# A change to a kernel

A Trainium2 kernel in raw Bass. Each change is traced through the code before it is run; then its result is given, and at the end why.

## The inputs

From the reference program:

~~~python
D_MODEL = 1024
BATCH = 1
SEQ = 256
DEPTH = 2
DEC_BATCH = 1
DEC_SEQ = 256
PAST_LEN = 128
GRID_W = 64
Q_BLOCK = 128
ROPE_THETA = 10000.0
EPS = 1e-6
N_HEADS_A = 8
N_KV_HEADS_A = 2
HEAD_DIM_A = 64
N_HEADS_B = 8
QK_NOPE_DIM = 64
QK_ROPE_DIM = 32
V_DIM_B = 64
Q_LORA = 256
KV_LORA = 128
WIDTH_A = N_HEADS_A * HEAD_DIM_A
WIDTH_B = N_HEADS_B * V_DIM_B
D_MIX = WIDTH_A + WIDTH_B
KV_WIDTH_A = N_KV_HEADS_A * HEAD_DIM_A
D_IN = WIDTH_A + 2 * KV_WIDTH_A + Q_LORA + KV_LORA + QK_ROPE_DIM
D_FF = 2816
CONV_W = 3
N_MOD = 6
kernel_name = "hybrid_gqa_mla_convffn_encoder"
_drawn_inputs = setup_inputs
def setup_inputs(seed: int = 0) -> dict:
    key = jax.random.key(seed)
    ks = jax.random.split(key, 24)
    f32 = jnp.float32
    def nrm(k, shape, scale):
        return jax.random.normal(k, shape, f32) * scale
    def gain(k, shape):
        return 1.0 + 0.02 * jax.random.normal(k, shape, f32)
    return {
        "x_prompt": nrm(ks[0], (BATCH, SEQ, D_MODEL), 1.0),
        "x_sample": nrm(ks[1], (DEC_BATCH, DEC_SEQ, D_MODEL), 1.0),
        "c_prompt": nrm(ks[2], (BATCH, D_MODEL), 1.0),
        "c_sample": nrm(ks[3], (DEC_BATCH, D_MODEL), 1.0),
        "w_ada": nrm(ks[4], (DEPTH, D_MODEL, N_MOD * D_MODEL), 0.02),
        "b_ada": nrm(ks[5], (DEPTH, N_MOD * D_MODEL), 0.01),
        "g_attn": gain(ks[6], (DEPTH, D_MODEL)),
        "w_in": nrm(ks[7], (DEPTH, D_MODEL, D_IN), D_MODEL ** -0.5),
        "g_q_a": gain(ks[8], (DEPTH, HEAD_DIM_A)),
        "g_k_a": gain(ks[9], (DEPTH, HEAD_DIM_A)),
        "g_cq": gain(ks[10], (DEPTH, Q_LORA)),
        "w_uq": nrm(ks[11], (DEPTH, Q_LORA, N_HEADS_B * (QK_NOPE_DIM + QK_ROPE_DIM)), Q_LORA ** -0.5),
        "g_ckv": gain(ks[12], (DEPTH, KV_LORA)),
        "w_ukv": nrm(ks[13], (DEPTH, KV_LORA, N_HEADS_B * (QK_NOPE_DIM + V_DIM_B)), KV_LORA ** -0.5),
        "g_out_a": gain(ks[14], (DEPTH, WIDTH_A)),
        "g_out_b": gain(ks[15], (DEPTH, WIDTH_B)),
        "w_o": nrm(ks[16], (DEPTH, D_MIX, D_MODEL), D_MIX ** -0.5),
        "g_ffn": gain(ks[17], (DEPTH, D_MODEL)),
        "w_up": nrm(ks[18], (DEPTH, D_MODEL, 2 * D_FF), D_MODEL ** -0.5),
        "conv_w": nrm(ks[19], (DEPTH, CONV_W, 2 * D_FF), CONV_W ** -0.5),
        "conv_b": nrm(ks[20], (DEPTH, 2 * D_FF), 0.01),
        "w_down": nrm(ks[21], (DEPTH, D_FF, D_MODEL), D_FF ** -0.5),
        "g_final": gain(ks[22], (D_MODEL,)),
    }
def setup_inputs(seed=0):
    import zlib
    import numpy as np
    out = dict(_drawn_inputs(seed))
    spreads = {}
    factors = {'g_attn': 8.0,
     'g_q_a': 8.0,
     'g_k_a': 8.0,
     'g_cq': 8.0,
     'g_ckv': 6.842,
     'g_out_a': 7.082,
     'g_out_b': 7.209,
     'g_ffn': 5.532,
     'conv_b': 8.0,
     'g_final': 2.821}
    for name, (base, spread) in spreads.items():
        noise = np.random.default_rng([zlib.crc32(name.encode()), seed]).standard_normal(out[name].shape)
        drawn = base * np.exp(spread * noise) if base else spread * noise
        out[name] = __import__('jax').numpy.asarray(drawn.astype(out[name].dtype))
    for name, factor in factors.items():
        out[name] = (out[name] * factor).astype(out[name].dtype)
    return out
~~~

## The kernel

This version passes the check below. Parts that the changes do not touch are left out, as marked.

~~~python
from contextlib import ExitStack
import concourse.bass as bass
import numpy as np
from concourse import mybir
F32 = mybir.dt.float32
F32R = mybir.dt.float32r
ALU = mybir.AluOpType
ACT = mybir.ActivationFunctionType
AX_X = mybir.AxisListType.X
P = 128
D_MODEL = 1024
DEPTH = 2
SEQ = 256
NSEQ = 2
T = NSEQ * SEQ
TT = T // P
KD = D_MODEL // P
# ... lines 18 to 30 left out
N_MOD = 6
# ... lines 32 to 38 left out
CHUNKS = [(C_Q, HEADS * HD, 2), (C_CQ, Q_LORA + KV_LORA + ROT, 2), (C_K, 2 * KV_HEADS * HD, 4)]
S_CHUNK = [0, KD // 2, KD]
LAT_BANK = (2, 3, 2)
SLOT = 1024
RING = 4
GROUPS = [8, 8, 6]
S_IN = 0
S_UQ = S_IN + 10
S_UKV = S_UQ + 2
S_WO = S_UKV + 1
S_FFN = S_WO + KD
# ... lines 50 to 55 left out
SLOTS = _at
assert sum(GROUPS) == FT
# ... lines 58 to 63 left out
PC_CW = PC_BADA + N_MOD * KD
PC_CB = PC_CW + 3 * 2 * FT
NPC = PC_CB + 2 * FT
SHIFT_A, SCALE_A, GATE_A, SHIFT_F, SCALE_F, GATE_F = range(N_MOD)
PAIRS = [("a", s, (p, p + 4)) for s in range(NSEQ) for p in range(4)]
PAIRS += [("b", s, (h, h + 1)) for s in range(NSEQ) for h in range(0, HEADS, 2)]
NP = len(PAIRS)
NA = NP // 2
def pair_tile(j):
    group, _, heads = PAIRS[j]
    return heads[0] if group == "a" else KD // 2 + heads[0] // 2
N_EVENTS = 3 * KD // 2
# ... lines 76 to 102 stand in the diff
ADA_TAKES = {key: n for key, _, n in ADA_PLAN}
ADA_SLOT_AT = [0] * KD + [at for _, at, n in ADA_PLAN for _ in range(n)]
N_ADA = KD * len(ORDER)
assert len(ADA_SLOT_AT) == N_ADA, len(ADA_SLOT_AT)
AHEAD = 2 * RING
def behind(k):
    at = ADA_SLOT_AT[k - ADA_RING]
    if k < KD + ADA_RING:
        return RING + k - KD
    attention = at - at % SLOTS + S_WO - 1
    return min(at + AHEAD, attention + RING + 1) if at <= attention else at + AHEAD
ADA_BEHIND = [behind(k) for k in range(KD, N_ADA)]
ADA_BEHIND = [max(ADA_BEHIND[:k + 1]) for k in range(len(ADA_BEHIND))]
assert ADA_BEHIND[-1] < DEPTH * SLOTS
def plan_banks(L, count):
    use = {}
    def take(key, bank):
        use[key] = (bank, count[bank])
# ... lines 121 to 154 left out
def encoder_kernel(nc, x_t, x_rows, c_t, c_rows, w_slots, shift_slots, ada_slots, params, g_qk, g_fin, tables, q_table, ident_d, y_t):
    ctx = ExitStack()
    with ctx:
        base = [16512]
        def sem(name):
            return ctx.enter_context(nc.semaphore(name))
# ... lines 161 to 176 left out
        ada_raw = put("ada_raw", [P, 4, SLOT])
        c_all = put("c_all", [P, NSEQ, SLOT])
        ada_prod = put("ada_prod", [P, SLOT])
# ... lines 180 to 187 left out
        cact = put("cact", [P, KD, NSEQ])
# ... lines 189 to 192 left out
        ident = put("ident", [P, P])
# ... lines 194 to 203 left out
        rinv = put("rinv", [P, NP, 4])
        va = put("va", [P, TT, KV_HEADS, HD])
        tq = put("tq", [P, SEQ])
        scale1 = put("scale1", [P, KD])
        part = put("part", [P, 2, KD, NSEQ])
        unread = put("unread", [P, 6 * DEPTH + 1])
        assert base[0] <= nc.sbuf_usable_end, base[0]
# ... lines 211 to 221 left out
        prob = put("prob", [P, 2, 4, SEQ], at=at_att)
# ... lines 223 to 229 left out
        shift0 = put("shift0", [P, KD, SLOT], at=at_act)
# ... lines 231 to 233 left out
        x_tok = put("x_tok", [P, TT, D_MODEL], at=at_proj)
        c_row = put("c_row", [P, D_MODEL], at=at_h)[0:NSEQ, :]
# ... lines 236 to 241 stand in the diff
        ps = ctx.enter_context(nc.psum_tensor("ps", [P, 8, 512], F32))
        def qk_stat(r, h0, nh):
# ... lines 244 to 274 left out
        hi_done = sem("hi_done")
        split_done = sem("split_done")
# ... lines 277 to 282 stand in the diff
        full = [sem(f"bank_full{b}") for b in range(8)]
        free = [sem(f"bank_free{b}") for b in range(8)]
# ... lines 285 to 306 left out
        qt_ready = sem("qt_ready")
# ... lines 308 to 311 left out
        s_full = sem("s_full")
        pt_full = sem("pt_full")
# ... lines 314 to 322 stand in the diff
        group_root = sem("group_root")
        on_ready = sem("on_ready")
# ... lines 325 to 340 left out
        def wait_full(eng, L, key, plus=0):
            eng.wait_ge(full[bank(key)], n_use(L, key) + 1 + plus)
        def wait_free(eng, L, key, plus=0):
# ... lines 344 to 356 left out
        block = ctx.enter_context(nc.Block())
        N_LOADS = 1
# ... lines 359 to 366 stand in the diff
                sp.dma_start(w_raw[:, j, :], w_slots[n]).then_inc(raw_landed[j], 16)
            def load_shift(k):
                sp.dma_start(shift0[:, k, :], shift_slots[k]).then_inc(shift0_landed[k], 16)
            def load_x(q):
                sp.dma_start(x[:, 2 * q:2 * q + 2, :], x_t[:, 2 * q:2 * q + 2, :]).then_inc(x_landed[q], 16)
            def load_rows(t):
                sp.dma_start(x_tok[:, t, :], x_rows[:, t, :]).then_inc(rows_landed[t], 16)
            sp.dma_start(cact[:], c_t).then_inc(c_landed, 16)
            sp.dma_start(c_row, c_rows).then_inc(c_landed, 16)
            sp.dma_start(ident[:], ident_d).then_inc(ident_landed, 16)
            load_ada(0, 0)
            sp.dma_start(par[:, 0, 0:PC_FIRST], params[:, 0, 0:PC_FIRST]).then_inc(par_first_landed, 16)
# ... lines 379 to 403 left out
            sp.dma_start(gqk[:], g_qk).then_inc(tables_landed, 16)
            sp.dma_start(tab[:], tables).then_inc(tables_landed, 16)
            sp.dma_start(tq[:], q_table).then_inc(q_table_landed, 16)
            load_x(3)
            load_shift(7)
            sp.dma_start(par[:, 0, PC_FIRST:], params[:, 0, PC_FIRST:]).then_inc(par_landed, 16)
            sp.dma_start(par[:, 1, :], params[:, 1, :]).then_inc(par_landed, 16)
            sp.dma_start(gfin[:], g_fin).then_inc(loaded, 16)
# ... lines 412 to 417 left out
            for s, k0, k1 in stores:
                c = slice(s * SEQ, (s + 1) * SEQ)
                sp.wait_ge(y_done, KD * s + k1)
                sp.dma_start(y_t[:, k0:k1, c], x[:, k0:k1, c]).then_inc(stored, 16)
            sp.wait_ge(stored, 16 * len(stores))
        @block.gpsimd
        def _(pool):
# ... lines 425 to 450 left out
            def head_tables(L):
                if L == 0:
                    pool.wait_ge(tables_landed, 32)
                    nc.gpsimd.tensor_scalar(gqk[:, :, 0, :], gqk[:, :, 0, :], HD ** -0.5, None, ALU.mult)
# ... lines 455 to 457 left out
                for w in range(2):
                    g = gqk[:, L, w:w + 1, :]
                    nc.gpsimd.tensor_tensor(cg(L)[:, w], cos_a, g.broadcast_to([P, 2, HD]), ALU.mult)
                    for f in range(2):
                        nc.gpsimd.tensor_tensor(quarter(sg_t(L)[:, w], f), quarter(sin_a, f),
                                                quarter(g, 1 - f).broadcast_to([P, 2, 2, HD // 4]), ALU.mult)
                nc.gpsimd.drain()
                pool.sem_inc(tables_ready, 1)
            for L in range(DEPTH):
                if L == 0:
                    for n in range(RING):
                        lo_slot(n, n)
                    head_tables(0)
# ... lines 471 to 483 stand in the diff
                    total = (ssum if group == "a" else ssq_b)[:, c]
                    pool.wait_ge(o_done, NP * L + j + 1)
                    if k % 4 == 0:
                        nc.gpsimd.tensor_tensor(total, o_t[:, k, c], o_t[:, k, c], ALU.mult)
                    else:
                        nc.gpsimd.tensor_tensor(o_sq[:, 0, :], o_t[:, k, c], o_t[:, k, c], ALU.mult)
                        nc.gpsimd.drain()
                        nc.gpsimd.tensor_tensor(total, total, o_sq[:, 0, :], ALU.add)
# ... lines 492 to 499 stand in the diff
                        n = L * SLOTS + S_WO + 1 + (i - 2) // 4
                        lo_quarter(n % RING, n, (i - 2) % 4)
                lo_slots(L * SLOTS + S_WO + 4, L * SLOTS + SLOTS)
        @block.tensor
        def _(pe):
            mm = nc.tensor.matmul
            pe.sem_inc(slot_free, RING - 1)
            def slot(L, s):
                pe.wait_ge(split_done, L * SLOTS + s + 1)
                return (L * SLOTS + s) % RING
            def product(out, stat, mov, first, last, release=0):
                hh = mm(out, stat[0], mov[0], start=first, stop=False)
                hl = mm(out, stat[0], mov[1], start=False, stop=False)
# ... lines 513 to 516 left out
                return mm(out, stat[1], mov[0], start=False, stop=last)
            def norm_sums(n, s):
                pe.wait_ge(ssum_ready, 2 * (n - 1) + s + 1)
                for t in range(2):
                    last = mm(ps[:, 6 + s, SEQ + t:SEQ + t + 1], ssum[:, (2 * s + t) * P:(2 * s + t + 1) * P], ones[:, 0:1],
# ... lines 522 to 620 left out
            for L in range(DEPTH):
                if L == 0:
# ... lines 623 to 627 left out
                    pe.wait_ge(c_rows_ready, NSEQ)
                def part(c, j, k, t, out, first, last, release=0):
                    _, width, n = CHUNKS[c]
# ... lines 631 to 700 left out
                for n in range(HEADS):
# ... lines 702 to 704 left out
                    for k in range(2):
                        at = (n % 4 * 2 + k) * P
                        last = product(ps[:, bank(key), :], [r[:, j, at:at + P] for r in (w_hi, w_lo)],
                                       [r[:, k, :] for r in (ct_hi, ct_lo)], k == 0, k == 1,
                                       {0: 2, 4: 1}.get(n, 0) * int(k == 0))
# ... lines 710 to 722 left out
                def expand_keys(p):
                    j = (L * SLOTS + S_UKV) % RING
# ... lines 725 to 727 left out
                            [r[:, j, p * P:p * P + P] for r in (w_hi, w_lo)], [latent(r, 2) for r in range(2)],
                            True, True).then_inc(full[bank(key)], 1)
# ... lines 730 to 735 stand in the diff
                    for q in range(2):
                        last = nc.tensor.transpose(ps[:, QT_BANK, q * P:q * P + P],
                                                   proj[:, 2 * s + q, C_Q + heads[0] * P:C_Q + heads[0] * P + P], ident[:])
                    last.then_inc(qt_full, 1)
                def scores(j):
                    group, s, heads = PAIRS[j]
                    c = slice(s * SEQ, (s + 1) * SEQ)
                    if group == "a":
                        pe.wait_ge(qt_ready, NA * L + j + 1)
                    if j == 0:
                        pe.wait_ge(ka_ready, L + 1)
                        for b, key in enumerate((("kv", 0), "krt")):
                            pe.wait_ge(free[b], n_use(L, key) + 1)
                    elif j == 1:
                        pe.wait_ge(ct_ready, 3 * L + 3)
                    else:
                        pe.wait_ge(exp_ready, 4 * (NP * L + j - 1))
                    if j == NA:
                        pe.wait_ge(krt_ready, L + 1)
                    for q in range(2):
                        if group == "a":
                            parts = [(q_t[:, j % 2, q * P:q * P + P], ka_t[:, c])]
                        else:
                            p, at = heads[0] // 2, s * SEQ + q * P
                            parts = [(qn[:, p, at:at + P], kn[:, p, c]), (qr[:, p, at:at + P], kr_t[:, c])]
                        for n, (st, mv) in enumerate(parts):
                            for u in range(2):
                                r = slice(64 * u, 64 * u + 64)
                                last = mm(ps[:, S_BANK[j % 2] + u, q * SEQ:(q + 1) * SEQ], st[r], mv[r], start=n == 0,
                                          stop=n == len(parts) - 1)
                    last.then_inc(s_full, 1)
                def prob_transposes(j):
                    if j == 0:
# ... lines 769 to 780 stand in the diff
                                if j == 0 and u + q + k == 0:
                                    last.then_inc(slot_free, 1)
                    last.then_inc(pt_full, 1)
                def outputs(j):
                    group, s, heads = PAIRS[j]
                    if j == 0:
# ... lines 787 to 792 stand in the diff
                            v = va[:, 2 * s + k, u, :] if group == "a" else vb[:, 2 * s + k, heads[u], :]
                            last = mm(ps[64 * u:64 * u + 64, O_BANK, 0:SEQ], v, prob_t[:, j % 2, u, k, :],
                                      start=(k == 0), stop=(k == 1))
                    last.then_inc(o_full, 1)
                def group_sums(n):
                    pe.wait_ge(o_summed, (NP - 1) * L + (NA, NA + 4, NP - 1)[n])
                    if n == 0:
                        pe.wait_ge(qt_ready, NA * (L + 1))
                        total = ssum[:]
                    else:
                        pe.wait_ge(on_ready, N_EVENTS * L + KD // 2)
                        total = ssq_b[:, (n - 1) * SEQ:n * SEQ]
                    last = mm(sum_view(n), ones[:], total, start=True, stop=n < 2)
                    if n == 2:
# ... lines 807 to 820 stand in the diff
                        expand_keys(0)
                    if i == 1:
                        expand_keys(1)
                        expand_keys(2)
                    if i == 2:
# ... lines 826 to 839 stand in the diff
                group_sums(2)
                for m in range(2, TAIL):
# ... lines 842 to 845 left out
                for g, n in enumerate(GROUPS):
                    peeled = 0
                    if g == 0:
                        peeled = 1
                        def up_part(s, i, half, k, release):
                            c = slice(s * SEQ, (s + 1) * SEQ)
                            key = ("up", 0, i, half)
                            j = (L * SLOTS + S_UP[0] + 2 * i + half) % RING
# ... lines 854 to 876 left out
                    with pe.Fori(peeled, n // 2) as it:
                        for e in range(2):
                            for half in range(2):
                                key = ("up", g, e, half)
                                pe.wait_ge(split_done, 4 * it + (L * SLOTS + S_UP[g] + 2 * e + half + 1))
# ... lines 882 to 898 left out
        def _(act):
# ... lines 900 to 909 left out
            def make_h(n, s, k0, k1):
# ... lines 911 to 913 left out
                if k0 == 0:
                    act.wait_ge(mod_ready, max(ADA_NUMBER[(L, sc)], ADA_NUMBER[(L, sh)]) + 1)
# ... lines 916 to 950 left out
            def hi_slot(j, n, landed):
                act.wait_ge(slot_free, n + 1)
                act.wait_ge(raw_landed[j], landed)
                nc.scalar.copy(w_hi[:, j, :], w_raw[:, j, :]).then_inc(hi_done, 1)
# ... lines 955 to 958 left out
            def group_roots(L, n):
                act.wait_ge(group_sum, 3 * L + n + 1)
                A(sum_view(n), sum_view(n), ACT.Sqrt, bias=eps[:], scale=1.0 / 512).then_inc(group_root, 1)
            def output_hi(L, e):
                k, c, hi, _ = event(e)
                act.wait_ge(on_ready, N_EVENTS * L + e + 1)
                nc.scalar.copy(hi, o_t[:, k, c]).then_inc(on_hi_ready, 1)
            act.wait_ge(c_landed, 32)
            A(c_row, c_row, ACT.Silu).then_inc(row_ready, 1)
            A(cact[:], cact[:], ACT.Silu).then_inc(c_ready, 1)
# ... lines 969 to 1004 left out
            for L in range(DEPTH):
                for s in range(4 if L > 0 else 5, 7):
                    split_hi(L, s)
                def root_of_heads(b):
                    _, h0, nh = QK_BLOCKS[b]
# ... lines 1010 to 1062 left out
                nc.scalar.copy(kr_t[:], ps[:, bank("krt"), :])
# ... lines 1064 to 1066 left out
                split_hi(L, S_WO + 1)
                def take_values(t):
                    key = ("val", t)
                    wait_full(act, L, key)
                    nc.scalar.copy(vb[:, t].rearrange("p h d -> p (h d)"), ps[:, bank(key), :]).then_inc(free[bank(key)], 1)
                def take_transposes(j):
# ... lines 1073 to 1075 left out
                    nc.scalar.copy(prob_t[:, j % 2, :, :, :],
# ... lines 1077 to 1080 left out
                for i in range(NP + 2):
# ... lines 1082 to 1084 left out
                        take_transposes(i - 2)
                    if i < NP:
                        act.wait_ge(max_ready, NP * L + i + 1)
# ... lines 1088 to 1093 stand in the diff
                        split_hi(L, S_WO + 3)
                    if i == NA + 4:
                        group_roots(L, 0)
                    if NA + 5 <= i < NA + 9:
# ... lines 1098 to 1104 stand in the diff
                for e in range(KD, N_EVENTS):
                    output_hi(L, e)
                for e in range(N_UPD - 4):
                    square(2 * L + 1, e)
                    if e < TAIL:
                        split_hi(L, S_WO + 4 + e)
                norm(2 * L + 1, L, S_WO + KD)
                split_hi(L, S_UP[0] + 4)
                prepare(ACT.Silu)
                for g, n in enumerate(GROUPS):
                    first = sum(GROUPS[:g])
                    with act.Fori(0, n // 2) as it:
                        for e in range(2):
# ... lines 1118 to 1128 left out
                            nc.scalar.copy(a_hi[:, bass.ds(2 * it + e, 1), :], af[:, e:e + 1, :]).then_inc(a_hi_ready, 1)
                            for half in range(2):
                                n0 = L * SLOTS + S_UP[g] + 5 + 2 * e + half
                                hi_slot(n0 % RING, RING * it + n0, 16 * it + 16 * (n0 // RING + 1))
                    if g < len(GROUPS) - 1:
                        with act.Fori(0, KD // 4) as it:
                            for e in range(4):
                                n0 = L * SLOTS + S_DOWN[g] + 5 + e
# ... lines 1137 to 1144 left out
                        norm(2 * L + 2, L, S_DOWN[g] + KD)
        @block.vector
# ... lines 1147 to 1159 stand in the diff
                V.drain()
                if s == NSEQ - 1:
                    dve.sem_inc(ada_used, 1)
                    if j == KD - 1:
                        finish(L, v, mod[:, L, v, :, :])
# ... lines 1165 to 1174 stand in the diff
                    V.tensor_copy(ps[:, 6 + s, :], c_all[:, s, 512 * half:512 * half + 512])
                V.drain()
                c_half[0] = half
            def ada_half_slot(n, q):
                L, v = ORDER[n]
# ... lines 1180 to 1186 stand in the diff
                                               in0=ada_raw[:, q % 4, 512 * t:512 * t + 512], scalar=1.0,
                                               in1=ps[:, 6 + s, :], op0=ALU.mult, op1=ALU.mult,
                                               accum_out=part[:, half, 2 * (q % 4) + t, s:s + 1])
                    V.drain()
                dve.sem_inc(ada_used, 1)
                if q == KD - 1:
                    V.tensor_tensor(mod[:, L, v, :, :], part[:, 0], part[:, 1], ALU.add)
                    V.drain()
                    finish(L, v, mod[:, L, v, :, :])
            def finish(L, v, total):
                m = mod[:, L, v, :, :]
                bias = par[:, L, PC_BADA + v * KD:PC_BADA + (v + 1) * KD]
                V.tensor_tensor(m, total, bias.rearrange("p (k o) -> p k o", o=1).broadcast_to([P, KD, NSEQ]), ALU.add)
                V.drain()
                if v in (SCALE_A, SCALE_F):
                    g0 = PC_GATTN if v == SCALE_A else PC_GFFN
                    V.tensor_scalar(m, m, 1.0, None, ALU.add)
                    V.drain()
                    V.tensor_tensor(m, m, par[:, L, g0:g0 + KD].rearrange("p (k o) -> p k o", o=1).broadcast_to(
                        [P, KD, NSEQ]), ALU.mult)
                    V.drain()
                dve.sem_inc(mod_ready, 1)
# ... lines 1209 to 1211 left out
            def scaled(n, s, k):
# ... lines 1213 to 1216 left out
                V.scalar_tensor_tensor(out=xn[:, k % 4, c], in0=x[:, k, c],
                                       scalar=mod[:, L, (SCALE_A, SCALE_F)[half], k, s:s + 1],
                                       in1=ps[:, 6 + s, 0:SEQ], op0=ALU.mult, op1=ALU.mult).then_inc(xn_ready, 1)
            def residual(n, s, k):
# ... lines 1221 to 1223 left out
                V.scalar_tensor_tensor(out=h_lo[:, k, c], in0=xn[:, k % 4, c],
                                       scalar=mod[:, L, (SHIFT_A, SHIFT_F)[half], k, s:s + 1],
                                       in1=h_hi[:, k, c].bitcast(F32), op0=ALU.add, op1=ALU.subtract).then_inc(h_ready, 1)
# ... lines 1227 to 1278 left out
            def final(s, k0, k1):
                c = slice(s * SEQ, (s + 1) * SEQ)
                if k0 == 0:
                    dve.wait_ge(roots_full, 4 * DEPTH + s + 1)
                    dve.wait_ge(loaded, 16 * N_LOADS)
                for k in range(k0, k1):
                    V.scalar_tensor_tensor(out=x[:, k, c], in0=x[:, k, c], scalar=gfin[:, k:k + 1], in1=ps[:, 6 + s, 0:SEQ],
                                           op0=ALU.mult, op1=ALU.mult).then_inc(y_done, 1)
# ... lines 1287 to 1290 left out
            def output_scaled(L, e):
                k, c, _, _ = event(e)
                V.scalar_tensor_tensor(out=o_t[:, k, c], in0=o_t[:, k, c], scalar=par[:, L, PC_GOUT + k:PC_GOUT + k + 1],
                                       in1=sum_view(e // (KD // 2)), op0=ALU.mult, op1=ALU.mult).then_inc(on_ready, 1)
# ... lines 1295 to 1329 left out
            dve.sem_inc(ada_used, 4)
            def scale_sum(k, s):
                if s == 0:
                    dve.wait_ge(ada_landed[k % 4], 16 * (k // 4 + 1))
# ... lines 1334 to 1338 left out
                if s == NSEQ - 1:
                    dve.sem_inc(ada_used, 1)
# ... lines 1341 to 1360 left out
            for k in range(KD):
                if k % 2 == 0:
                    dve.wait_ge(x_landed[k // 2], 16)
                for s in range(NSEQ):
                    c = slice(s * SEQ, (s + 1) * SEQ)
                    V.scalar_tensor_tensor(out=xn[:, k % 4, c], in0=x[:, k, c], scalar=mod[:, 0, SCALE_A, k, s:s + 1],
                                           in1=ps[:, 6 + s, 0:SEQ], op0=ALU.mult, op1=ALU.mult).then_inc(xn_ready, 1)
# ... lines 1368 to 1379 left out
            for L in range(DEPTH):
# ... lines 1381 to 1434 left out
                ada_at(L, ("in", 1))
# ... lines 1436 to 1438 left out
                for t in range(TT):
                    V.tensor_scalar(proj[:, t, C_CQ:C_CKV], ps[:, 4 + t, C_CQ:C_CKV], st_lat[:, 0, t:t + 1], None, ALU.mult)
                    V.tensor_scalar(proj[:, t, C_CKV:C_KR], ps[:, 4 + t, C_CKV:C_KR], st_lat[:, 0, 4 + t:5 + t], None,
                                    ALU.mult)
# ... lines 1443 to 1445 left out
                for e in range(2):
                    for f in range(2):
                        V.tensor_tensor(rot_view(kr_tmp[:, e::2, :], f), rot_view(kr[:, e::2, :], 1 - f),
                                        rot_view(sin_b[:, e:e + 1, :], f).broadcast_to([P, 2, 2, ROT // 4]), ALU.mult)
                for e in range(2):
                    V.tensor_tensor(kr_cos[:, e::2, :], kr[:, e::2, :], cos_b[:, e:e + 1, :].broadcast_to([P, 2, ROT]),
                                    ALU.mult)
                V.drain()
                for t in range(TT):
# ... lines 1455 to 1466 stand in the diff
                def halves(ap):
                    return ap.rearrange("p (s t) -> p s t", s=NSEQ)
                for p in range(HEADS // 2):
                    key = ("uq", HEADS // 2 + p)
                    wait_full(dve, L, key)
                    V.tensor_tensor(halves(qr[:, p, :]), halves(ps[:, bank(key), :]),
# ... lines 1473 to 1479 stand in the diff
                        dve.wait_ge(s_full, NP * L + j - 1)
                    V.tensor_copy(q_t[:, j % 2, :], ps[:, QT_BANK, 0:SEQ])
                    V.drain()
                    dve.sem_inc(qt_ready, 1)
                def maxima(j):
                    b = S_BANK[j % 2]
                    dve.wait_ge(s_full, NP * L + j + 1)
                    V.tensor_reduce(out=nmx[:, j, :], in_=ps[:, b:b + 2, :].rearrange("p u (q k) -> p (u q) k", q=2),
                                    op=ALU.max, axis=AX_X, negate=True).then_inc(max_ready, 1)
# ... lines 1489 to 1499 left out
                    dve.sem_inc(free[bank(key)], 1)
                def scale_rows(j):
# ... lines 1502 to 1511 stand in the diff
                    o = ps[:, O_BANK, 0:SEQ]
# ... lines 1513 to 1527 stand in the diff
                    if i == 1:
                        take_keys(1)
                    if i >= 1:
                        scale_rows(i - 1)
                    if i == 1:
# ... lines 1533 to 1544 stand in the diff
                        output_scaled(L, 1)
                    if i == NA + 6:
                        output_lo(L, 0)
                        output_scaled(L, 2)
                    if i == NA + 7:
# ... lines 1550 to 1568 left out
                norm(2 * L + 1, lambda m: ("wo", m), lambda i: ("wo_half", i), GATE_A, lambda m: ada_at(L, ("wo", m)))
                c_half[0] = None
                for g, n in enumerate(GROUPS):
                    first = sum(GROUPS[:g])
                    def tile(i, quad):
                        e = i % 2
                        at = 4 * quad + (first + i)
                        for half in range(2):
# ... lines 1577 to 1579 left out
                            for tap, (dst, src) in ((0, (1, 0)), (2, (0, 1))):
                                u3 = u_sb[:, e, half, :].rearrange("p (s t) -> p s t", s=2)
                                p3 = ps[:, b, :].rearrange("p (s t) -> p s t", s=2)
                                V.scalar_tensor_tensor(
                                    out=u3[:, :, dst:dst + SEQ - 1], in0=p3[:, :, src:src + SEQ - 1],
                                    scalar=par[:, L, bass.ds(at + (PC_CW + tap * 2 * FT + half * FT), 1)],
                                    in1=u3[:, :, dst:dst + SEQ - 1], op0=ALU.mult, op1=ALU.add)
# ... lines 1587 to 1590 left out
                        V.tensor_tensor(af[:, e, :], sil[:, e, :], u_sb[:, e, 0, :], ALU.mult)
# ... lines 1592 to 1597 left out
                    for i in range(n):
                        tile(i % 4, i // 4)
                        ada_at(L, ("up", g, i))
                        if g == len(GROUPS) - 1 and i == n - 2:
                            V.memset(ssum[:], 0.0)
                            V.drain()
                    if g < len(GROUPS) - 1:
                        for m in range(KD):
# ... lines 1606 to 1612 stand in the diff
        q = d // 4
        t = np.arange(SEQ)
        pos = np.stack([t // GRID_W, t % GRID_W], -1).astype(np.float32)
        inv = np.float32(THETA) ** (-np.arange(q, dtype=np.float32) / np.float32(q))
        ang = (pos[:, :, None] * inv).astype(np.float32)
        c, s = np.cos(ang), np.sin(ang)
        cos = np.stack([c, c], 2).reshape(2, P, d).transpose(1, 0, 2).reshape(P, 2 * d)
        sin = np.stack([-s, s], 2).reshape(2, P, d).transpose(1, 0, 2).reshape(P, 2 * d)
        out.append(np.stack([cos, sin], 1))
    return np.ascontiguousarray(np.concatenate(out, -1), np.float32)
def _query_table():
    t = _tables().reshape(P, 2, -1)[:, :, 2 * HD:].reshape(P, 2, 2, ROT)
    rope = t.transpose(1, 3, 2, 0).reshape(2 * ROT, SEQ) * np.float32(QK_B ** -0.5)
    return np.concatenate([rope, rope], 0)
def _columns(v, n):
    return np.moveaxis(v.reshape(*v.shape[:-1], n, P), -1, 0)
def _pack(inp):
    f = {k: np.asarray(v) for k, v in inp.items()}
    xs = np.concatenate([f["x_prompt"].reshape(SEQ, D_MODEL), f["x_sample"].reshape(SEQ, D_MODEL)], 0)
    x_t = xs.T.reshape(KD, P, T).transpose(1, 0, 2)
    cs = np.concatenate([f["c_prompt"], f["c_sample"]], 0)
    c_t = cs.reshape(NSEQ, KD, P).transpose(2, 1, 0)
    x_rows = xs.reshape(TT, P, D_MODEL).transpose(1, 0, 2)
    first = f["w_ada"][0].reshape(KD, P, N_MOD, KD, P).transpose(2, 3, 1, 0, 4).reshape(N_MOD, KD, P, SLOT)
    ada = f["w_ada"].reshape(DEPTH, D_MODEL, N_MOD, KD, P).transpose(0, 2, 3, 4, 1)
    shift = first[SHIFT_A]
    ada = ada[[L for L, _ in ORDER], [v for _, v in ORDER]]
    halved = ada.reshape(-1, KD // 2, 2, P, 2, SLOT // 2).transpose(0, 4, 1, 3, 2, 5).copy()
# ... lines 1641 to 1647 stand in the diff
    order = []
    base_cq = wa + 2 * kva
    order += list(range(base_cq, base_cq + Q_LORA + KV_LORA + ROT))
    for p in range(4):
        for g in range(2):
            order += list(range((p + 4 * g) * HD, (p + 4 * g + 1) * HD))
    order += list(range(wa, wa + 2 * kva))
    w_in = w_in[:, :, order]
    for c, (col, width, n) in enumerate(CHUNKS):
        v = w_in[:, :, col:col + width].reshape(DEPTH, KD // n, n, P, width).transpose(0, 1, 3, 2, 4)
        at = S_IN + S_CHUNK[c]
        slots[:, at:at + KD // n, :, 0:n * width] = v.reshape(DEPTH, KD // n, P, n * width)
    v = f["w_uq"].reshape(DEPTH, 2, P, HEADS, QK_B)
    rot = v[..., NOPE:]
    swapped = rot.reshape(*rot.shape[:-1], 2, 2, ROT // 4)[..., ::-1, :].reshape(rot.shape)
    for s, w in enumerate((v[..., :NOPE], np.concatenate([rot, swapped], -1))):
        slots[:, S_UQ + s] = w.reshape(DEPTH, 2, P, HEADS // 2, P).transpose(0, 2, 3, 1, 4).reshape(DEPTH, P, SLOT)
    v = f["w_ukv"].reshape(DEPTH, P, HEADS, 2, HD).transpose(0, 1, 3, 2, 4)
    slots[:, S_UKV] = v.reshape(DEPTH, P, SLOT)
    def by_column_tile(w, k):
        n = w.shape[2] // P
        return w.reshape(DEPTH, k, P, n, P).transpose(0, 3, 2, 1, 4).reshape(DEPTH, n, P, k * P)
    mix = [h * HD + d for p in range(4) for h in (p, p + 4) for d in range(HD)]
    slots[:, S_WO:S_WO + KD] = by_column_tile(f["w_o"][:, mix + list(range(wa, D_MODEL))], KD)
    up = by_column_tile(f["w_up"], KD)
    first = 0
    for g, n in enumerate(GROUPS):
# ... lines 1675 to 1703 left out
~~~

## The check

Each version is built for the chip and then run in the instruction-level simulator with its race detector on. The run must end, and the outputs must be finite and agree with the reference within bounds. A version can fail by a data race, a semaphore race, a deadlock, NaN or inf, wrong values, a read of memory that it has not written, or a refusal by the build. The simulator fills memory that was never written with NaN and refuses most reads of bytes that still belong to an earlier tile. The race detector takes semaphore waits and drains, with what follows from them, as order. Queue order serves between TensorE's matmuls and transposes, except in the row-tile case below; on another engine it does not order a compute instruction's write after an earlier compute instruction's read, whatever the distance. It also counts as data races, when nothing orders them, two engines on one PSUM bank and 32-partition quadrant, reads included; two matmuls from different row tiles of one tiling mode into one bank and quadrant; and two Pool instructions in which different Q7 cores both read or both write the same 16 partitions, the cores being counted from each operand's start partition. A wait on an engine's compute instruction covers its earlier compute instructions. Most reads of SBUF or PSUM bytes last written under another tensor's name are refused, padding included.

## Change 1, to the kernel above

~~~diff
--- before.py
+++ after.py
@@ -76,27 +76,37 @@
 SUM_BANK = (6, 6, 4)
 S_BANK, PT_BANK, QT_BANK, O_BANK = (0, 2), 4, 6, 7
 QK_BLOCKS = [(0, 0, 8), (1, 8, 2)]
-ORDER = [(0, SCALE_A), (0, GATE_A), (0, SHIFT_F), (0, SCALE_F), (0, GATE_F),
+ORDER = [(0, SCALE_A), (0, SCALE_F), (0, GATE_A), (0, SHIFT_F), (0, GATE_F),
          (1, SHIFT_A), (1, SCALE_A), (1, GATE_A), (1, SCALE_F), (1, SHIFT_F), (1, GATE_F)]
-ADA_NUMBER = {v: n for n, v in enumerate(ORDER)}
+READY = [(0, SCALE_A), (0, GATE_A), (0, SHIFT_F), (0, SCALE_F)] + ORDER[4:]
+ADA_NUMBER = {v: n for n, v in enumerate(READY)}
 ADA_RING = 4
+STREAMED = (2, 3)
+N_PE = KD * len(STREAMED)
+STREAM_ENDS = [4 * a + 3 for a in range(len(STREAMED))]
+DVE_SLOTS = [(n, j) for n in range(len(ORDER)) if n not in STREAMED for j in range(KD)]
+K_PE = KD + KD // 2
+def stream(n, j):
+    if n in STREAMED:
+        return K_PE + KD * STREAMED.index(n) + j
+    i = DVE_SLOTS.index((n, j))
+    return i if i < K_PE else i + N_PE
 PC_FIRST = PC_BADA + 2 * KD
-HALVED = (4, 5, 6, 7, 8, 10)
+HALVED = (4, 5, 6, 7, 8, 9, 10)
 def ada_half(n, q):
     return (n + q // 4) % 2
 TAIL = KD - 4
 N_UPD = TAIL + 2 * (KD - TAIL)
 def ada_plan():
-    plan = [(("in", 1), 6, 2), (("in", 2), S_UQ, 2)]
-    plan += [(("unit", i), S_WO - 1, 1) for i in range(NP)]
+    plan = [(("in", 1), 6, 2), (("in", 2), S_UQ, 1), (("in", 3), S_UQ, 1)]
+    plan += [(("stream", i), S_WO - 1, 1) for i in range(N_PE)]
     plan += [(("wo", m), S_WO + m, 1) for m in range(TAIL)]
-    ups = [[1] * 8, [1, 2, 1, 2, 1, 2, 1, 1], [2, 2, 1, 1, 1, 0]]
+    ups = [[1, 2, 1, 2, 1, 2, 1, 2], [2, 2, 1, 2, 1, 2, 1, 2], [2, 2, 2, 2, 1, 0]]
     downs = [[0, 1, 1, 1, 1, 1, 1, 1], [0, 1, 1, 1, 1, 1, 1, 1], [0] * 8]
     for g in range(len(GROUPS)):
         plan += [(("up", g, i), S_UP[g] + 2 * i, n) for i, n in enumerate(ups[g])]
         plan += [(("down", g, m), S_DOWN[g] + m, n) for m, n in enumerate(downs[g])]
     plan = [((0,) + key, at, n) for key, at, n in plan]
-    plan += [((1, "unit", i), SLOTS + S_WO - 1, 1) for i in (7, 8, 9, 10, 11, 13, 14, 15)]
     plan += [((1, "up", 0, i), SLOTS + S_UP[0] + 2 * i, 1) for i in range(GROUPS[0])]
     return plan
 ADA_PLAN = ada_plan()
@@ -236,6 +246,13 @@
         sq_qk = put("sq_qk", [P, TT, HEADS * HD], at=at_o)
         rope_tmp = put("rope_tmp", [P, TT, HEADS * HD], at=at_o + 8192)
         sq_k = proj[:, :, C_V:C_V + P]
+        c_pad = ada_prod[:, 0:KD * 32].rearrange("p (k c) -> p k c", k=KD)
+        sel = scale1[:, 0:NSEQ]
+        def part_sb(h):
+            at = KD * 32 + h % 3 * SEQ
+            return ada_prod[:, at:at + SEQ]
+        def stream_sums(a):
+            return ps[:, O_BANK, SEQ + a * KD * NSEQ:SEQ + (a + 1) * KD * NSEQ]
         u_sb = put("u_sb", [P, 2, 2, T], at=at_proj)
         sil = put("sil", [P, 2, T], at=at_proj + 8192)
         af = put("af", [P, 2, T], at=at_proj + 12288)
@@ -277,6 +294,10 @@
         slot_free = sem("slot_free")
         ada_landed = [sem(f"ada_landed{j}") for j in range(4)]
         ada_used = sem("ada_used")
+        ada_streamed = sem("ada_streamed")
+        c_padded = sem("c_padded")
+        part_taken = sem("part_taken")
+        stream_full = sem("stream_full")
         mod_ready = sem("mod_ready")
         c_ready = sem("c_ready")
         c_rows_ready = sem("c_rows_ready")
@@ -314,9 +335,7 @@
         o_full = sem("o_full")
         o_done = sem("o_done")
         pt_ready = sem("pt_ready")
-        rin_ready = sem("rin_ready")
-        first_scaled = sem("first_scaled")
-        second_scaled = sem("second_scaled")
+        rows_scaled = sem("rows_scaled")
         o_summed = sem("o_summed")
         last_sq = sem("last_sq")
         group_sum = sem("group_sum")
@@ -359,8 +378,13 @@
         @block.sync
         def _(sp):
             def load_ada(n_vec, kt):
-                sp.wait_ge(ada_used, 8 * n_vec + kt + 1)
-                sp.dma_start(ada_raw[:, kt % 4, :], ada_slots[8 * n_vec + kt]).then_inc(ada_landed[kt % 4], 16)
+                k = KD * n_vec + kt
+                before = k - ADA_RING
+                if K_PE <= before < K_PE + N_PE:
+                    sp.wait_ge(ada_streamed, before - K_PE + 1)
+                else:
+                    sp.wait_ge(ada_used, ADA_RING + before + 1 - (N_PE if before >= K_PE else 0))
+                sp.dma_start(ada_raw[:, kt % 4, :], ada_slots[k]).then_inc(ada_landed[kt % 4], 16)
             def load_slot(n):
                 j = n % RING
                 sp.wait_ge(raw_free, n + 1)
@@ -471,13 +495,6 @@
                 lo_slots(L * SLOTS + (RING if L == 0 else 0), L * SLOTS + S_WO + 1)
                 if L + 1 < DEPTH:
                     head_tables(L + 1)
-                def scale_rows(j):
-                    pool.wait_ge(rin_ready, NP * L + j + 1)
-                    for c in (2, 3):
-                        nc.gpsimd.tensor_scalar(prob[:, j % 2, c, :], prob[:, j % 2, c, :], rinv[:, j, c:c + 1], None,
-                                                ALU.mult)
-                    nc.gpsimd.drain()
-                    pool.sem_inc(second_scaled, 1)
                 def add_squares(j):
                     group, s, _ = PAIRS[j]
                     k, c = pair_tile(j), slice(s * SEQ, (s + 1) * SEQ)
@@ -492,8 +509,6 @@
                     nc.gpsimd.drain()
                     pool.sem_inc(o_summed, 1)
                 for i in range(NP + 1):
-                    if i < NP:
-                        scale_rows(i)
                     if i >= 2:
                         add_squares(i - 2)
                     if 2 <= i < 14:
@@ -730,6 +745,8 @@
                 def fill(j):
                     _, s, heads = PAIRS[j]
                     pe.wait_ge(qt_ready, NA * L + j)
+                    if L == 0 and j >= 3:
+                        pe.wait_ge(part_taken, j - 2)
                     if j == 0:
                         key = ("uq", QT_BANK)
                         pe.wait_ge(free[QT_BANK], n_use(L, key) + 1)
@@ -769,12 +786,9 @@
                         for p in (1, 2):
                             pe.wait_ge(free[bank(("key", p))], n_use(L, ("key", p)) + 1)
                     pe.wait_ge(pt_ready, NP * L + j)
+                    pe.wait_ge(rows_scaled, NP * L + j + 1)
                     for u in range(2):
-                        if u == 1:
-                            pe.wait_ge(second_scaled, NP * L + j + 1)
                         for q in range(2):
-                            if u == 0:
-                                pe.wait_ge(first_scaled, 2 * (NP * L + j) + q + 1)
                             for k in range(2):
                                 last = nc.tensor.transpose(ps[:, PT_BANK + u, k * SEQ + q * P:k * SEQ + q * P + P],
                                                            prob[:, j % 2, 2 * u + q, k * P:k * P + P], ident[:])
@@ -787,6 +801,8 @@
                         pe.wait_ge(va_ready, 2 * L + 2)
                         pe.wait_ge(free[O_BANK], n_use(L, ("key", 3)) + 1)
                     pe.wait_ge(o_done, NP * L + j)
+                    if L == 0 and j < 4 * len(STREAMED):
+                        stream_select(j)
                     pe.wait_ge(pt_ready, NP * L + j + 1)
                     for k in range(2):
                         for u in range(2):
@@ -807,14 +823,34 @@
                         pe.wait_ge(last_sq, L + 1)
                         last = mm(sum_view(n), ones[:], o_sq[:, 1, :], start=False, stop=True)
                     last.then_inc(group_sum, 1)
+                def stream_products(h):
+                    if h == 0:
+                        pe.wait_ge(c_padded, 1)
+                    if h + 2 < NA:
+                        pe.wait_ge(qt_ready, h + 3)
+                    pe.wait_ge(part_taken, h)
+                    for r in range(2):
+                        k = K_PE + 2 * h + r
+                        pe.wait_ge(ada_landed[k % 4], 16 * (k // 4 + 1))
+                        for g in range(4):
+                            last = mm(ps[32 * g:32 * g + 32, QT_BANK, 0:SEQ], c_pad[:, 4 * r + g, :],
+                                      ada_raw[:, k % 4, g * SEQ:(g + 1) * SEQ], start=r == 0, stop=r == 1)
+                        last.then_inc(ada_streamed, 1)
+                def stream_select(h):
+                    pe.wait_ge(part_taken, h + 1)
+                    for f in range(2):
+                        at = h % 4 * 2 * NSEQ + f * NSEQ
+                        last = mm(stream_sums(h // 4)[:, at:at + NSEQ], part_sb(h)[:, f * P:f * P + P], sel, start=True,
+                                  stop=True)
+                    last.then_inc(stream_full, 1)
                 expand_values(0)
                 fill(0)
                 expand_values(1)
                 for i in range(NP + 3):
+                    if i < NP:
+                        scores(i)
                     if i + 1 < NA:
                         fill(i + 1)
-                    if i < NP:
-                        scores(i)
                     if i == 0:
                         expand_values(2)
                         expand_values(3)
@@ -826,14 +862,15 @@
                         expand_keys(3)
                     if i == NP + 1:
                         out_part(L, 0, (0, 1))
+                        group_sums(1)
                     if 0 <= i - 2 < NP:
                         prob_transposes(i - 2)
+                    if L == 0 and 0 <= i - 1 < 4 * len(STREAMED):
+                        stream_products(i - 1)
                     if 0 <= i - 3:
                         outputs(i - 3) if i < NP + 2 else None
                     if i == NA + 3:
                         group_sums(0)
-                    if i == NP - 1:
-                        group_sums(1)
                 out_part(L, 0, (2, 3))
                 outputs(NP - 1)
                 out_part(L, 1, range(KD // 2))
@@ -1088,6 +1125,11 @@
                         for c in range(4):
                             A(prob[:, i % 2, c, :], ps[:, S_BANK[i % 2] + c // 2, (c % 2) * SEQ:(c % 2 + 1) * SEQ],
                               ACT.Exp, bias=nmx[:, i, c:c + 1], accum_out=rsum[:, i, c:c + 1]).then_inc(exp_ready, 1)
+                    if L == 0 and 0 <= i - 1 < 4 * len(STREAMED):
+                        act.wait_ge(ada_streamed, 2 * i)
+                        if i - 1 >= 3:
+                            act.wait_ge(stream_full, i - 3)
+                        nc.scalar.copy(part_sb(i - 1), ps[:, QT_BANK, 0:SEQ]).then_inc(part_taken, 1)
                     if i == 4:
                         split_hi(L, S_WO + 2)
                     if i == 8:
@@ -1098,7 +1140,7 @@
                         output_hi(L, i - NA - 5)
                     if i == NP:
                         prepare(ACT.Sqrt)
-                        group_roots(L, 1)
+                group_roots(L, 1)
                 for e in range(KD // 2, KD):
                     output_hi(L, e)
                 group_roots(L, 2)
@@ -1147,13 +1189,16 @@
         def _(dve):
             V = nc.vector
             taken = [KD]
+            def landed(n, j):
+                dve.wait_ge(ada_landed[j % 4], 16 * (stream(n, j) // 4 + 1))
             def ada_at(L, key):
                 for _ in range(ADA_TAKES.get((L,) + key, 0)):
-                    (ada_half_slot if taken[0] // KD in HALVED else ada_slot)(taken[0] // KD, taken[0] % KD)
+                    n, j = DVE_SLOTS[taken[0]]
+                    (ada_half_slot if n in HALVED else ada_slot)(n, j)
                     taken[0] += 1
             def ada_part(n, j, s):
                 if s == 0:
-                    dve.wait_ge(ada_landed[j % 4], 16 * (2 * n + j // 4 + 1))
+                    landed(n, j)
                 L, v = ORDER[n]
                 V.scalar_tensor_tensor(out=ada_prod[:], in0=ada_raw[:, j % 4, :], scalar=1.0, in1=c_all[:, s, :],
                                        op0=ALU.mult, op1=ALU.mult, accum_out=mod[:, L, v, j, s:s + 1])
@@ -1165,10 +1210,6 @@
             def ada_slot(n, j):
                 for s in range(NSEQ):
                     ada_part(n, j, s)
-            def ada_step(L, i, s):
-                if ADA_TAKES.get((L, "unit", i), 0):
-                    ada_part(taken[0] // KD, taken[0] % KD, s)
-                    taken[0] += s
             c_half = [None]
             def silu_to_psum(half):
                 for s in range(NSEQ):
@@ -1180,7 +1221,7 @@
                 half = ada_half(n, q)
                 if c_half[0] != half:
                     silu_to_psum(half)
-                dve.wait_ge(ada_landed[q % 4], 16 * (2 * n + q // 4 + 1))
+                landed(n, q)
                 for t in range(2):
                     for s in range(NSEQ):
                         V.scalar_tensor_tensor(out=ada_prod[:, 512 * s:512 * s + 512],
@@ -1455,12 +1496,14 @@
                     dve.sem_inc(free[4 + t], 1)
                 four = [r[:].rearrange("p t (o d) -> p t o d", o=1).broadcast_to([P, TT, 4, ROT]) for r in (kr_cos, kr_tmp)]
                 V.tensor_tensor(kr_pad[:], four[0], four[1], ALU.add).then_inc(kr_ready, 1)
+                ada_at(L, ("in", 2))
                 for i in range(2):
                     latent_lo(i)
                 rotate(1)
                 scale_heads(1)
                 for b in range(2):
                     dve.sem_inc(free[b], 1)
+                ada_at(L, ("in", 3))
                 latent_lo(2)
                 if L == 0:
                     dve.wait_ge(q_table_landed, 16)
@@ -1473,7 +1516,18 @@
                                     tq[:].rearrange("p (o t) -> p o t", o=1).broadcast_to([P, NSEQ, SEQ]), ALU.mult)
                     V.drain()
                     dve.sem_inc(free[bank(key)], 1)
-                ada_at(L, ("in", 2))
+                def pad_c():
+                    V.memset(c_pad, 0.0)
+                    V.tensor_reduce(out=sel, in_=ident[:].rearrange("p (j c) -> p c j", j=4)[:, 0:NSEQ, :], op=ALU.add,
+                                    axis=AX_X)
+                    V.drain()
+                    V.tensor_copy(c_pad[:, :, 0:NSEQ], cact[:])
+                    V.drain()
+                    dve.sem_inc(c_padded, 1)
+                def take_stream(a):
+                    dve.wait_ge(stream_full, 4 * (a + 1))
+                    L, v = ORDER[STREAMED[a]]
+                    finish(L, v, stream_sums(a).rearrange("p (k s) -> p k s", s=NSEQ))
                 def take_fill(j):
                     dve.wait_ge(qt_full, NA * L + j + 1)
                     if j >= 2:
@@ -1502,10 +1556,9 @@
                     dve.wait_ge(exp_ready, 4 * (NP * L + j + 1))
                     V.reciprocal(rinv[:, j, :], rsum[:, j, :])
                     V.drain()
-                    dve.sem_inc(rin_ready, 1)
-                    for c in range(2):
-                        V.tensor_scalar(prob[:, j % 2, c, :], prob[:, j % 2, c, :], rinv[:, j, c:c + 1], None,
-                                        ALU.mult).then_inc(first_scaled, 1)
+                    V.tensor_tensor(prob[:, j % 2], prob[:, j % 2],
+                                    rinv[:, j, :].rearrange("p (c o) -> p c o", o=1).broadcast_to([P, 4, SEQ]),
+                                    ALU.mult).then_inc(rows_scaled, 1)
                 def take_outputs(j):
                     _, s, _ = PAIRS[j]
                     k, c = pair_tile(j), slice(s * SEQ, (s + 1) * SEQ)
@@ -1513,15 +1566,17 @@
                     dve.wait_ge(o_full, NP * L + j + 1)
                     V.tensor_copy(o_t[:, k, c], o)
                     V.drain()
+                    if L == 0 and j in STREAM_ENDS:
+                        take_stream(STREAM_ENDS.index(j))
                     dve.sem_inc(o_done, 1)
                     if j == NP - 1:
                         V.tensor_tensor(o_sq[:, 1, :], o_t[:, k, c], o_t[:, k, c], ALU.mult).then_inc(last_sq, 1)
                 take_fill(0)
                 for i in range(NP + 1):
+                    if i < NP:
+                        maxima(i)
                     if i + 1 < NA:
                         take_fill(i + 1)
-                    if i < NP:
-                        maxima(i)
                     if i == 0:
                         take_values(3)
                         take_keys(0)
@@ -1533,12 +1588,10 @@
                         take_keys(2)
                     if i == 2:
                         take_keys(3)
-                    if i < NP:
-                        ada_step(L, i, 0)
                     if i >= 3:
                         take_outputs(i - 3)
-                    if i < NP:
-                        ada_step(L, i, 1)
+                    if L == 0 and i in (0,):
+                        pad_c()
                     if i == NA + 5:
                         group_inverse(L, 0)
                         output_scaled(L, 0)
@@ -1606,7 +1659,7 @@
                             update_x(L, ("down", g, m), m, GATE_F, done=False)
                             ada_at(L, ("down", g, m))
                 norm(2 * L + 2, lambda m: ("down", len(GROUPS) - 1, m), lambda i: ("down_half", i), GATE_F, lambda m: None)
-            assert taken[0] == N_ADA, taken
+            assert taken[0] == len(DVE_SLOTS), taken
 def _tables():
     out = []
     for d in (HD, ROT):
@@ -1641,7 +1694,12 @@
     for n in HALVED:
         for q in range(KD):
             ada[n, q] = halved[n, ada_half(n, q), q % 4].reshape(P, SLOT)
-    ada = ada.reshape(-1, P, SLOT).copy()
+    by_rows = f["w_ada"].reshape(DEPTH, 2, 4, P, N_MOD, 4, SEQ).transpose(0, 4, 5, 1, 3, 2, 6)
+    by_rows = by_rows.reshape(DEPTH, N_MOD, KD, P, SLOT)
+    for n in STREAMED:
+        ada[n] = by_rows[ORDER[n]]
+    order = sorted(((stream(n, j), n, j) for n in range(len(ORDER)) for j in range(KD)))
+    ada = np.stack([ada[n, j] for _, n, j in order])
     slots = np.zeros((DEPTH, SLOTS, P, SLOT), np.float32)
     w_in = f["w_in"]
     wa, kva = HEADS * HD, KV_HEADS * HD
~~~

### Trace

1. Hunks, in order.
 - Plan: `ORDER`, `READY`, `STREAMED`, `stream()`, `HALVED`, `ada_plan`. These index the ada slots.
 - Views: `c_pad` and `part_sb` in `ada_prod`, `sel` in `scale1`, `stream_sums` in bank 7.
 - Semaphores: four added; `rows_scaled` replaces three.
 - SP: `load_ada` waits.
 - Pool: `scale_rows` removed.
 - PE: `fill` wait, `prob_transposes` wait, `stream_products` (bank 6), `stream_select` (bank 7), scores/fill swap, `group_sums(1)` moved.
 - ACT: copy from bank 6 to `part_sb`; `group_roots(L, 1)` moved.
 - DVE: `landed`, unit steps removed, ada calls moved, `pad_c`, `take_stream`, one-op row scaling, maxima/fill swap.
 - Host: `by_rows` and sorted order.

2. Counts. The plan gives 8 initial, 4 "in", 16 stream, 4 "wo", ups 12+13+9, downs 7+7, and 8 in layer 1. That is 88 = `N_ADA`. Without the stream it is 72 = `len(DVE_SLOTS)`. `K_PE` is 12, so DVE takes stream positions 0..11, PE 12..27, DVE 28..87. "in" takes n=1 j=0..3 and "wo" j=4..7, neither halved. All later vectors (4..10) are in `HALVED`. Layer 0 ends with n=9, layer 1 takes n=10. The counts agree.

3. Readiness order. `take_stream` finishes GATE_A at j=3 and SHIFT_F at j=7; SCALE_F finishes at "wo" 3. That is `READY` 1, 2, 3, so the `mod_ready` wait of 4 before the FFN `make_h` is right. GATE_F (n=4) needs 8 slots and group 0's ups take 12 before the first down update.

4. SP waits and ring. For k=12, before=8, and `ada_used` 13 is the initial 4 plus nine slots. For k=16, before=12: `ada_streamed` 1. For k=31, before=27: 16. For k=32, before=28: 4+28+1-16=17, the thirteenth DVE slot, which is position 28. Buffers are k % 4; `KD` and `N_PE` are multiples of 4, so `j % 4` in `landed` names the same one, and the count `16 * (k // 4 + 1)` fits.

5. Can SP stall a needed weight load? `behind` gives 14 for k=12,13 and 17 for k=14..31. Slots 14..17 are thus queued before the stall on `ada_streamed`. ACT's `split_hi(L, S_WO + 2)` and `S_WO + 3` in the loop need slots 15 and 16; Pool's quarters need 14..16. Slot 18 waits until PE trip 8, and no printed attention line needs it. In the ups, k is queued behind the slot of k-4 plus 8; that load needs slot at+4 split. ACT splits at+5 and at+6 in that tile after `a_hi`, which precedes DVE's `ada_at`, and at+4 a tile earlier. No cycle there.

6. Arithmetic. `by_rows` puts row (r,g,p), column (h,col) at slot 2h+r, partition p, element g*256+col. `stream_products` multiplies by `c_pad[:, 4 * r + g, :]`, the matching K tile, into partitions 32g.., accumulating over r. `sel[p, c]` sums the identity over 32j+c, so `stream_select` adds the four g rows of sequence c. Output column `h % 4 * 4 + 2f + c` is (k=2h+f, s). Zero padding leaves the other rows at 0. The K=128 tiles share one row tile; column groups start at 0/32/64/96.

7. Are the operands initialised? `c_pad` occupies 0..255 of `ada_prod`, `part_sb` 256..1023. `pad_c` memsets, drains, copies `cact`, drains, then increments `c_padded`; PE waits 1 before h=0. ACT writes `part_sb` after `ada_streamed`, itself after `c_padded`, so DVE's earlier scratch writes are ordered. The four matmuls cover all 128 partitions of bank 6. The other uses of `scale1` and its dtype are left out; nothing printed contradicts the reuse.

8. Bank 6 is shared by fills, the DVE copy, stream matmuls and the ACT copy. On PE trip 1: `fill(2)`, then products(0) waits `qt_ready` 3, DVE's copy of fill 2. ACT waits `ada_streamed` 2 and gives `part_taken` 1. `fill(3)` waits `part_taken` 1. Trip 4: `fill(5)` waits 3, products(3) waits `qt_ready` 6 and `part_taken` 3. Trip 8: products(7) waits `part_taken` 7, with all eight fills already covered. `group_sums(0)` on trip 11 follows `stream_select(7)`, which waited `part_taken` 8. Every pair of engines is separated by a wait.

9. `part_sb` has three parts. Copy h=3 overwrites part 0; ACT waits `stream_full` 1 at i=4, select(0), issued at PE trip 3. For h=7, i=8, the wait is 5, select(4). DVE's "wo" scratch comes after `take_stream(1)` waited `stream_full` 8, and select(7) follows the last products on PE.

10. Bank 7. Does select's `start=True` damage an output group? It precedes `outputs(j)`'s own start and follows `o_done` j, so no group is open. As the Trainium skill's PSUM page states, a start clears bits over bank and quadrants, not data, so `stream_sums` survives later outputs starts. `take_stream` reads before the `o_done` increment; `finish` drains, and PE's next bank-7 write waits for it. The first select waits `free[O_BANK]`.

11. Circular waits on trip i. PE: scores(i), fill(i+1) [ACT i-1], transposes(i-2) [`rows_scaled` i-1, from DVE trip i-1], products(i-1) [DVE's take_fill(i+1), which needs only scores(i) and that fill], outputs(i-3). ACT trip i needs transposes(i-2), maxima(i), products(i-1), and an older select. DVE's take_outputs(i-3) follows its take_fill. Trip 0: `take_fill(0)` precedes the loop, scores(0) then fill(1), and DVE takes maxima(0) then fill(1). All progress.

12. Row scaling. The reciprocal is drained before `V.tensor_tensor`; shapes are [P,4,256] on both inputs, all from partition 0. PE waits `rows_scaled` j+1 before any transpose, replacing all three removed waits. ACT's next write of that half follows `pt_full`. Pool's `add_squares` retains its own `o_done` wait; `lo_quarter`'s body is left out.

13. Moved `group_sums(1)`, trip 17: `on_ready` 4 comes from the DVE trips around `NA + 7`, `o_summed` 12 from output 11; both need only earlier PE work. Those four scalings are the last reads of `sum_view(0)`. ACT's roots now follow transposes(15), which PE issues right after the sums and which need no root. DVE's inverse location is left out, but scaling 15 on DVE's trip 16 already fed the transposes.

14. DVE hazards: `sel` and the memset are disjoint; the ada op drains precede `pad_c`. The unit-step removal takes its calls of `ada_part`, with their waits, out of the loop. `finish` has one PSUM input.

15. Nothing found fails. The riskiest access is ACT's read of bank 6 between DVE's fill copy and PE's next transpose; `pe.wait_ge(part_taken, j - 2)` with `pe.wait_ge(qt_ready, h + 3)` closes it. The remaining doubt is in omitted lines, chiefly `scale1`. The forecast is a pass.

Verdict before the run: it passes the check (chance of passing: 82 in 100).

### Result

The version passed the check.

## Why change 1 passed

A near version failed with a data race:

~~~text
PsumBankConflict: PSUM bank conflict (core 0): Activation READ(ps) and the earlier PE WRITE(ps) both use PSUM bank 6, partitions 0-31, and nothing orders them: the earlier instruction is PE instruction #496 and engine Activation is only synchronized with PE instructions through #485.
Prior Instruction I-1807 :  PE Matmult wait:S[ada_landed1]>=64 out=[dt.float32@ps_set+3072:[[4096, 32], [1, 256]]] in=[dt.float32@ada_raw_57_set+1024:[[4096, 128], [1, 256]], dt.float32@ada_prod_59_set+128:[[1024, 128], [1, 32]]] start_tensor_calc=False stop_tensor_calc=True tile_size=(128, 32) tile_position=(0, 0) 
[cut]
~~~

From that version to this one:

~~~diff
--- before.py
+++ after.py
@@ -297,5 +297,4 @@
         ada_streamed = sem("ada_streamed")
         c_padded = sem("c_padded")
-        part_full = sem("part_full")
         part_taken = sem("part_taken")
         stream_full = sem("stream_full")
@@ -838,5 +837,4 @@
                                       ada_raw[:, k % 4, g * SEQ:(g + 1) * SEQ], start=r == 0, stop=r == 1)
                         last.then_inc(ada_streamed, 1)
-                    pe.sem_inc(part_full, 1)
                 def stream_select(h):
                     pe.wait_ge(part_taken, h + 1)
@@ -1129,5 +1127,5 @@
                               ACT.Exp, bias=nmx[:, i, c:c + 1], accum_out=rsum[:, i, c:c + 1]).then_inc(exp_ready, 1)
                     if L == 0 and 0 <= i - 1 < 4 * len(STREAMED):
-                        act.wait_ge(part_full, i)
+                        act.wait_ge(ada_streamed, 2 * i)
                         if i - 1 >= 3:
                             act.wait_ge(stream_full, i - 3)
~~~

The fragile place is bank 6: PE accumulates a stream product there and ACT then copies it into `part_sb`. ACT must not read until the last matmul has completed. The line that ensures this is `act.wait_ge(ada_streamed, 2 * i)`. `ada_streamed` is raised by `last.then_inc(ada_streamed, 1)`, attached to the last matmul of each row r. Trip i copies product h = i-1, and 2*(h+1) = 2i, so the wait covers both rows of that product.

In the near version ACT waited `part_full`, raised by a bare `pe.sem_inc(part_full, 1)` after the matmuls. The message says ACT was synchronized with PE only through #485, while #496, a closing matmul (`stop_tensor_calc=True`) into partitions 0-31 of bank 6, was still unordered.

The deciding rule is on the Trainium skill's PSUM page: a sequencer instruction waits only for earlier instructions to be dispatched, so the increment belongs on the producing matmul. The message agrees for the bare increment.

The other direction is held too: ACT's copy raises `part_taken`, and PE waits `part_taken` j-2 in `fill` and h in `stream_products` before writing bank 6 again.

The trace in hindsight. The forecast was right. Step 8 decided it, with step 7: the ACT copy waits `ada_streamed` 2 for the first product, and the count 2i holds through h=7 (16 increments in all). Neither step said that the increment ACT waits for sits on the matmul itself, which is what the near version's wait on `part_full` lacked; step 15 named the right access, ACT's read of bank 6, but closed it with the waits for PE's next writes, not with the wait that orders the read after the matmuls.

Steps 5, 7, 12 and 13 leaned on omitted lines, among them other uses of `scale1`, the body of `lo_quarter` and the place of DVE's inverse. The pass settles those doubts for the simulator only; the chip was not run.

To carry over. When another engine reads a PSUM bank after matmuls, check that what it waits on covers the last matmul (an increment on that matmul or a later one, or a signal that follows a wait for it or an explicit drain) and that the count covers every matmul of that product; a bare PE increment after them, with no such wait or drain before it, does not order the read.
